# A change to a kernel

A Trainium2 kernel in Tile. Each change is traced through the code before it is run; then its result is given, and at the end why.

## The inputs

From the reference program:

~~~python
D_MODEL = 1024
BATCH = 1
SEQ = 1024
DEPTH = 1
N_META = 16
CHUNK = 128
META_PAD = CHUNK - N_META
RET_HEADS = 4
RET_DK = 128
RET_DV = 256
ATT_HEADS = 8
ATT_GROUPS = 2
ATT_HD = 128
WINDOW = 128
ROPE_THETA = 10000.0
EPS = 1e-6
NEG_INF = -1e30
RET_QK = RET_HEADS * RET_DK
RET_V = RET_HEADS * RET_DV
ATT_Q = ATT_HEADS * ATT_HD
ATT_KV = ATT_GROUPS * ATT_HD
IN_SPLIT = (RET_QK, RET_QK, RET_V, RET_V, ATT_Q, ATT_KV, ATT_KV, ATT_Q, D_MODEL, D_MODEL)
D_IN = 2 * RET_QK + 2 * RET_V + 2 * ATT_Q + 2 * ATT_KV + 2 * D_MODEL
kernel_name = "hybrid_retention_swa_encoder_block"
_drawn_inputs = setup_inputs
def setup_inputs(seed: int = 0) -> dict:
    key = jax.random.key(seed)
    ks = jax.random.split(key, 12)
    f32 = jnp.float32
    nrm = jax.random.normal
    base_decay = jnp.log(2.0 ** (5.0 + jnp.arange(RET_HEADS, dtype=f32)) - 1.0)
    return {
        "x": nrm(ks[0], (BATCH, SEQ, D_MODEL), f32),
        "meta_tokens": nrm(ks[1], (N_META, D_MODEL), f32),
        "pre_norm_w": 1.0 + 0.02 * nrm(ks[2], (DEPTH, D_MODEL), f32),
        "w_in": nrm(ks[3], (DEPTH, D_MODEL, D_IN), f32) * D_MODEL ** -0.5,
        "ret_decay_fwd": base_decay[None] + 0.1 * nrm(ks[4], (DEPTH, RET_HEADS), f32),
        "ret_decay_bwd": base_decay[None] + 0.1 * nrm(ks[5], (DEPTH, RET_HEADS), f32),
        "ret_norm_w": 1.0 + 0.02 * nrm(ks[6], (DEPTH, RET_V), f32),
        "w_ret_branch": nrm(ks[7], (DEPTH, RET_V, D_MODEL), f32) * RET_V ** -0.5,
        "attn_sink": 0.5 * nrm(ks[8], (DEPTH, ATT_HEADS), f32),
        "w_attn_branch": nrm(ks[9], (DEPTH, ATT_Q, D_MODEL), f32) * ATT_Q ** -0.5,
        "w_out": nrm(ks[10], (DEPTH, D_MODEL, D_MODEL), f32) * D_MODEL ** -0.5,
        "post_norm_w": 1.0 + 0.02 * nrm(ks[11], (DEPTH, D_MODEL), f32),
    }
def setup_inputs(seed=0):
    import zlib
    import numpy as np
    out = dict(_drawn_inputs(seed))
    spreads = {}
    factors = {}
    for name, (base, spread) in spreads.items():
        noise = np.random.default_rng([zlib.crc32(name.encode()), seed]).standard_normal(out[name].shape)
        drawn = base * np.exp(spread * noise) if base else spread * noise
        out[name] = __import__('jax').numpy.asarray(drawn.astype(out[name].dtype))
    for name, factor in factors.items():
        out[name] = (out[name] * factor).astype(out[name].dtype)
    return out
~~~

## The kernel

This version passes the check below. Parts that the changes do not touch are left out, as marked.

~~~python
from contextlib import ExitStack
import concourse.bass as bass
import concourse.tile as tile
from concourse import mybir
from concourse._compat import with_exitstack
F32 = mybir.dt.float32
R = mybir.dt.float32r
AF = mybir.ActivationFunctionType
ALU = mybir.AluOpType
D = 1024
SEQ = 1024
NM = 16
T = NM + SEQ
P = 128
KT = D // P
NB = SEQ // P
# ... lines 17 to 23 left out
N_GATE = 3
# ... lines 25 to 28 left out
def cols(c):
    return (0, NM) if c == 0 else (NM + P * (c - 1), NM + P * c)
@with_exitstack
def block_kernel(ctx: ExitStack, tc: tile.TileContext, xT, x, w_in, w_rb, w_ab, w_out, vecs, dec, sink,
                 post_w, rope, tab, out):
    nc = tc.nc
    PSUM = bass.MemoryType.PSUM
    keep = ctx.enter_context(tc.tile_pool(name="keep", bufs=1))
    w_stack = ExitStack()
    wp = w_stack.enter_context(tc.tile_pool(name="wp", bufs=1, side="right"))
    ps_stack = ExitStack()
    ps = ps_stack.enter_context(tc.tile_pool(name="ps", bufs=1, space=PSUM))
    dram = ctx.enter_context(tc.tile_pool(name="dram", bufs=1, space=bass.MemoryType.DRAM))
    def pj(name):
        return ps.tile([P, 512], F32, tag="pj", bufs=3, name=name)
    def p1(name):
        return ps.tile([P, 512], F32, tag="p1", bufs=2, name=name)
    def p2(name):
        return ps.tile([P, 512], F32, tag="p2", bufs=2, name=name)
    def p3(name):
        return ps.tile([P, 512], F32, tag="p3", bufs=1, name=name)
    oTr_d = dram.tile([KT, P, SEQ], F32, tag="oTr", name="oTr_d")
    oTa_d = dram.tile([KT, P, SEQ], F32, tag="oTa", name="oTa_d")
# ... lines 52 to 61 stand in the diff
        nc.vector.tensor_tensor(o, i, hi.bitcast(F32), ALU.subtract)
    ident = keep.tile([P, P], F32, name="ident")
    vec = keep.tile([P, 2 * KT], F32, name="vec")
    sinkc = keep.tile([P, 8], F32, name="sinkc")
    nsink = keep.tile([P, 8], F32, name="nsink")
    dtab = keep.tile([P, 28], F32, name="dtab")
    rcol = keep.tile([P, 9], F32, name="rcol")
    rbc = keep.tile([P, T], F32, name="rbc")
    rnw = keep.tile([P, KT], F32, name="rnw")
    mhalf = keep.tile([P, 16], F32, name="mhalf")
    nc.vector.memset(mhalf, -0.5)
    def load_w(src, u, act=False):
        hi, lo = [], []
        for s in range(2):
            raw = keep.tile([P, 4, 256], F32, tag="wr", bufs=2, name=f"wr{u}_{s}")
            nc.sync.dma_start(raw, src[u, :, 4 * s:4 * s + 4, :])
            h = wp.tile([P, 4, 256], R, tag="wh", bufs=4, name=f"wh{u}_{s}")
            l = wp.tile([P, 4, 256], R, tag="wl", bufs=4, name=f"wl{u}_{s}")
            if act:
                nc.scalar.copy(h, raw)
            else:
                pool_hi(h, raw)
            dve_lo(l, raw, h)
            hi.append(h)
            lo.append(l)
        return (lambda k, a, b: hi[k // 4][:, k % 4, a:b]), (lambda k, a, b: lo[k // 4][:, k % 4, a:b])
    big = [[keep.tile([P, 4, T], R, name=f"big{i}_{s}") for i in range(2)] for s in range(2)]
    xh = [big[0][k // 4][:, k % 4] for k in range(KT)]
    xl = [big[1][k // 4][:, k % 4] for k in range(KT)]
    def proj(w, m0, a, b, name):
        wh, wl = w
        t = pj(name)
        for k in range(KT):
            mm3(t[:, 0:b - a], wh(k, m0, m0 + P), wl(k, m0, m0 + P), xh[k][:, a:b], xl[k][:, a:b],
                k == 0, k == KT - 1)
        return t
    def projT(w, c, name):
# ... lines 99 to 101 left out
        for k in range(KT):
            mm3(t[0:b - a, 0:256], xh[k][:, a:b], xl[k][:, a:b], wh(k, 0, 256), wl(k, 0, 256), k == 0, k == KT - 1)
# ... lines 104 to 106 left out
    cr = ra.tile([P, T], F32, name="cr")
    sr = ra.tile([P, T], F32, name="sr")
    def rope_evac(t, a, b, o, nm):
        n = b - a
        m1 = ra.tile([P, 512], F32, tag="m1", bufs=2, name=f"m1_{nm}")
        m2 = ra.tile([P, 512], F32, tag="m2", bufs=2, name=f"m2_{nm}")
# ... lines 113 to 115 left out
        nc.gpsimd.tensor_tensor(o[:, 0:n], m1[:, 0:n], m2[:, 0:n], ALU.add)
# ... lines 117 to 127 left out
    def decays():
# ... lines 129 to 135 left out
        g.tensor_scalar(e2, e, 2.0, 1.0, op0=ALU.add, op1=ALU.mult)
# ... lines 137 to 139 left out
        g.tensor_scalar(acc, ss, 1.0 / 17, 1.0 / 15, op0=ALU.mult, op1=ALU.add)
# ... lines 141 to 163 left out
    with tc.tile_pool(name="setup", bufs=1, reuse_waits="tile") as st:
# ... lines 165 to 169 left out
        for i in range(2):
            raws.append(keep.tile([P, 4, 256], F32, tag="wr", bufs=2, name=f"wr0_{i}"))
            for j, lst in enumerate(wt):
                lst.append(wp.tile([P, 4, 256], R, tag="wl" if j else "wh", bufs=4, name=f"w0_{i}_{j}"))
        def w0_part(k0, k1):
            v = tuple(t[k0 // 4][:, k0 % 4:k0 % 4 + k1 - k0] for t in (raws, wt[0], wt[1]))
            nc.sync.dma_start(v[0], w_in[U_QK, :, k0:k1, :])
            if k0 == 4:
                nc.scalar.copy(v[1], v[0])
            else:
                pool_hi(v[1], v[0])
            dve_lo(v[2], v[0], v[1])
        w0_part(0, 1)
        nc.sync.dma_start(xr[0][:, 0:528], xT[0, :, 0:528])
        nc.sync.dma_start(xr[0][:, 528:T], xT[0, :, 528:T])
        w0_part(1, 2)
        nc.sync.dma_start(xr[1], xT[1])
        w0_part(2, 4)
        nc.sync.dma_start(xr[2], xT[2])
        nc.sync.dma_start(tabt, tab[:, MW:])
        nc.sync.dma_start(xr[3], xT[3])
        w0_part(4, 8)
        nc.sync.dma_start(xr[4], xT[4])
        nc.sync.dma_start(xr[5], xT[5])
        nc.sync.dma_start(xr[6], xT[6])
        nc.sync.dma_start(xr[7], xT[7])
# ... lines 196 to 201 left out
        def qk0_mm(k):
            for m0, a, b, o in outs:
                mm3(o[:, 0:b - a], w0[0](k, m0, m0 + P), w0[1](k, m0, m0 + P), xh[k][:, a:b], xl[k][:, a:b],
                    k == 0, k == KT - 1)
# ... lines 206 to 208 left out
        for k in range(KT):
            t = xr[k]
            parts = [(0, 528), (528, T)] if k == 0 else [(0, T)]
            for a, b in parts:
                nc.scalar.activation(xh[k][:, a:b], t[:, a:b], AF.Copy, scale=vec[:, k:k + 1])
                nc.vector.scalar_tensor_tensor(xl[k][:, a:b], t[:, a:b], vec[:, k:k + 1], xh[k][:, a:b].bitcast(F32),
                                               op0=ALU.mult, op1=ALU.subtract)
            if k < KT - 1:
                qk0_mm(k)
            q_ = st.tile([P, T], F32, tag="sq" if k else "sq0", bufs=4 if k else 1, name=f"sq{k}")
            nc.scalar.activation(q_, t, AF.Square)
            if k in (0, SQ2):
                sq.append(q_)
            else:
                (nc.gpsimd if k > SQ2 else nc.vector).tensor_tensor(sq[-1], sq[-1], q_, ALU.add)
# ... lines 224 to 229 left out
    nc.vector.tensor_scalar(ms[0:NM, 0:1], pms[0:NM, 0:1], 1.0 / D, EPS, op0=ALU.mult, op1=ALU.add)
    nc.vector.tensor_scalar(ms[:, 1:9], pms[:, 1:9], 1.0 / D, EPS, op0=ALU.mult, op1=ALU.add)
    nc.gpsimd.tensor_tensor(rcol, ms, mhalf[:, 0:9], ALU.pow)
    qk0_mm(KT - 1)
    nc.vector.tensor_copy(ident, tabt[:, 0:P])
    wv0 = load_w(w_in, U_V, act=True)
    pv0[0] = projT(wv0, 0, "pv0_0")
    for g, cs in enumerate(((0, 1, 2), (3, 4, 5, 6), (7, 8))):
        t = p1(f"rb{g}")
        base = cols(cs[0])[0]
        for c in cs:
            a, b = cols(c)
            n = b - a
            rw = ra.tile([P, P], F32, tag="rw", bufs=3, name=f"rw{c}")
            nc.scalar.copy(rw[0:n], rcol[0:n, c:c + 1].to_broadcast([n, P]))
            nc.tensor.matmul(t[:, a - base:b - base], rw[0:n], ident[0:n, 0:n], start=True, stop=True)
        nc.scalar.copy(rbc[:, base:b], t[:, 0:b - base])
        nc.vector.tensor_tensor(cr[:, base:b], cr[:, base:b], rbc[:, base:b], ALU.mult)
        nc.vector.tensor_tensor(sr[:, base:b], sr[:, base:b], rbc[:, base:b], ALU.mult)
    decay_table((0,))
# ... lines 250 to 256 stand in the diff
    def kdb(h):
        return dtab[:, 4 + h:5 + h]
    def qdf(h):
        return dtab[:, 8 + h:9 + h]
    def qdb(h):
        return dtab[:, 12 + h:13 + h]
    def cdf(h):
        return dtab[:, 20 + h:21 + h]
    def cdb(h):
        return dtab[:, 24 + h:25 + h]
    r_stack = ExitStack()
    rp = r_stack.enter_context(tc.tile_pool(name="rp", bufs=1, reuse_waits="tile"))
    def evac_qk0():
        q, kt = [], ra.tile([P, 4, 272], F32, tag="kp", bufs=2, name="kr0")
        qk[0] = (q, kt)
        for i, (m0, a, b, t) in enumerate(outs[2:] + outs[:2]):
            if m0:
                o = kt[:, i]
            else:
                o = ra.tile([P, 512], F32, tag="q", bufs=6, name=f"qr0_{i}")
                q.append(o)
            rope_evac(t, a, b, o, f"qk0_{i}")
    def gen_qk(h):
        w = load_w(w_in, U_QK + h)
# ... lines 281 to 286 left out
        for i, (a, b) in enumerate(HALVES):
# ... lines 288 to 290 left out
            q.append(o)
            yield
    pend = []
    def retention(h, fill):
        q, kt = qk[h]
        qh, ql = [], []
        for i in range(2):
            a = rp.tile([P, 512], R, tag="qh", bufs=2, name=f"qh{h}_{i}")
            b = rp.tile([P, 512], R, tag="ql", bufs=2, name=f"ql{h}_{i}")
            qh.append(a)
            ql.append(b)
        wv = wv0 if h == 0 else load_w(w_in, U_V + h)
# ... lines 303 to 308 left out
        def ksl(c):
            if c == 0:
                return kt[:, 0, 0:NM]
            i = (c - 1) // 2
            o = P * ((c - 1) % 2) + (NM if i == 0 else 0)
            return kt[:, i, o:o + P]
        def stage1(c):
            n = NM if c == 0 else P
            pv = pv0.pop(c) if h == 0 and c in pv0 else projT(wv, c, f"pv{h}_{c}")
            vh = rp.tile([P, 256], R, tag="vh", bufs=4, name=f"vh{h}_{c}")
            vl = rp.tile([P, 256], R, tag="vl", bufs=4, name=f"vl{h}_{c}")
            nc.scalar.activation(vh[0:n], pv[0:n, 0:256], AF.Copy, scale=rcol[0:n, c:c + 1])
            nc.vector.scalar_tensor_tensor(vl[0:n], pv[0:n, 0:256], rcol[0:n, c:c + 1], vh[0:n].bitcast(F32),
                                           op0=ALU.mult, op1=ALU.subtract)
# ... lines 323 to 327 left out
            for d in ("f", "b"):
# ... lines 329 to 331 left out
                a = rp.tile([P, P], R, tag="kh" + d, bufs=2, name=f"kh{d}{h}_{c}")
                b = rp.tile([P, P], R, tag="kl" + d, bufs=2, name=f"kl{d}{h}_{c}")
                nc.scalar.activation(a[0:n], tr[0:n, 0:P], AF.Copy, scale=sc)
# ... lines 335 to 353 left out
        def stage2(c):
# ... lines 355 to 365 left out
            if "f" in kd:
                a, b = kd["f"]
                mm3(pk[:, 0:256], a[0:n], b[0:n], vh[0:n], vl[0:n], True, True)
                new = rp.tile([P, 256], F32, tag="S", bufs=2, name=f"Sf{h}_{c}")
# ... lines 370 to 393 left out
        def finish(c):
            o = op[c - 1]
            to = p1(f"to{h}_{c}")
            for e_ in range(2):
                nc.tensor.transpose(to[:, P * e_:P * e_ + P], o[:, P * e_:P * e_ + P], ident)
# ... lines 399 to 401 left out
            for e_ in range(2):
                nc.scalar.activation(ost[0][:, e_, w0:w0 + P], to[:, P * e_:P * e_ + P], AF.Copy,
                                     scale=rnw[:, 2 * h + e_:2 * h + e_ + 1])
            if c % 2 == 1:
                nc.sync.dma_start(
                    oTr_d[2 * h:2 * h + 2, :, P * (c - 1):P * (c + 1)].rearrange("e p t -> p e t"), ost[0])
        for c in range(NB, 0, -1):
            o = op[c - 1]
            if c > 1:
                nxt = kvb[c - 1]
                if c < NB:
                    nxt = rp.tile([P, 256], F32, tag="S", bufs=2, name=f"Sb{h}_{c}")
                    nc.vector.scalar_tensor_tensor(nxt, state["b"], cdb(h), kvb[c - 1], op0=ALU.mult, op1=ALU.add)
                state["b"] = nxt
                state["bs", c - 1] = split_state(nxt, f"b{h}_{c}")
            if c < NB:
                bh, bl = state["bs", c]
                pb = p3(f"pb{h}_{c}")
                mm3(pb[:, 0:256], qs(qh, c), qs(ql, c), bh, bl, True, True)
                nc.vector.scalar_tensor_tensor(o, pb[:, 0:256], qdb(h), o, op0=ALU.mult, op1=ALU.add)
# ... lines 422 to 426 left out
            nc.vector.tensor_scalar(rs, mv[:, 1:2], EPS, None, op0=ALU.add)
            nc.gpsimd.tensor_tensor(rs, rs, mhalf[:, 0:1], ALU.pow)
            nc.vector.tensor_scalar(o, o, mv[:, 0:1], rs, op0=ALU.subtract, op1=ALU.mult)
# ... lines 430 to 448 left out
    def gen_aq(hp, i):
        if not i:
            wq[hp] = load_w(w_in, U_AQ + hp)
            aq[hp] = {}
        a, b = HALVES[i]
        for e_ in range(2):
            t = proj(wq[hp], P * e_, a, b, f"paq{hp}_{i}{e_}")
            o = ra.tile([P, 512], F32, tag="q", bufs=6, name=f"aq{hp}_{i}{e_}")
            rope_evac(t, a, b, o, f"aq{hp}_{i}{e_}")
            aq[hp][e_, i] = o
# ... lines 459 to 461 left out
    def gen_ak(g):
        if not wak:
            wak.append(load_w(w_in, U_AK))
        kh, kl = (ra.tile([P, 4, 272], R, tag="kp", bufs=2, name=f"kT{s}{g}") for s in "hl")
        kT[g] = (kh, kl)
        for i, (a, b) in enumerate(PIECES):
            t = proj(wak[0], P * g, a, b, f"pak{g}_{i}")
            o = ra.tile([P, 272], F32, tag="ak", bufs=2, name=f"akr{g}_{i}")
            rope_evac(t, a, b, o, f"ak{g}_{i}")
            s = NM if i == 0 else 0
            nc.scalar.copy(kh[:, i, 0:256], o[:, s:s + 256])
            dve_lo(kl[:, i, 0:256], o[:, s:s + 256], kh[:, i, 0:256])
            if i == 0:
                for j in range(4):
# ... lines 476 to 481 stand in the diff
            for e_ in range(2):
                t = proj(w, P * e_, a, b, f"pgt{u}_{a}{e_}")
                o = ra.tile([P, 512], F32, tag="m1", bufs=2, name=f"gt{u}_{a}{e_}")
                nc.vector.tensor_tensor(o, t, rbc[:, a:b], ALU.mult)
                nc.sync.dma_start(tg_d[2 * u + e_, :, a - NM:b - NM], o)
                yield
    evac_qk0()
    for h in range(NH):
        fill, drain = filler([*([gen_qk(h + 1)] if h < 3 else [gen_ak(0), gen_aq(0, 0), gen_gate(7)])])
        retention(h, fill)
        drain()
    while pend:
        pend.pop(0)()
# ... lines 495 to 498 left out
    vm = ap.tile([P, 256], R, name="vm")
    pm = [ap.tile([P, 256], R, name=f"pm{i}") for i in range(2)]
    for t in (vm, pm[0], pm[1]):
        nc.vector.memset(t.bitcast(F32), 0.0)
    def gen_av():
        w = load_w(w_in, U_AV)
        for c in range(9):
            t = projT(w, c, f"pav{c}")
            if c == 0:
                mt = ap.tile([NM, 256], F32, name="vmt")
                nc.scalar.activation(mt, t[0:NM, 0:256], AF.Copy, scale=rcol[0:NM, 0:1])
                nc.vector.tensor_copy(vm[0:NM], mt)
                nc.vector.tensor_copy(vm[32:32 + NM], mt)
                dve_lo(vm[64:64 + NM], mt, vm[0:NM])
            else:
                nc.scalar.activation(vraw[:, c - 1], t[:, 0:256], AF.Copy, scale=rcol[:, c:c + 1])
            if c % 2 == 0:
                yield
    def attention(hp, fill):
        g = hp // 2
# ... lines 519 to 521 left out
        oa = [None]
        st1, st2 = {}, {}
        def vsplit(b):
            a_ = ap.tile([P, P], R, tag="vh", bufs=4, name=f"vh{hp}_{b}")
            b_ = ap.tile([P, P], R, tag="vl", bufs=4, name=f"vl{hp}_{b}")
            s = vraw[:, b, P * g:P * g + P]
            nc.scalar.copy(a_, s)
            dve_lo(b_, s, a_)
            vs[b] = (a_, b_)
        def stage1(n):
# ... lines 532 to 546 left out
            i, o0 = n // 4, P * (n % 4)
            nm_ = ap.tile([P, 2], F32, tag="nm", bufs=3, name=f"nm{hp}_{n}")
            den = ap.tile([P, 2], F32, tag="den", bufs=3, name=f"den{hp}_{n}")
            es = ap.tile([P, 2], F32, tag="es", bufs=3, name=f"es{hp}_{n}")
            pt = []
            for e_ in range(2):
                hd = 2 * hp + e_
                qr = aq[hp][e_, i][:, o0:o0 + P]
                a_ = ap.tile([P, P], R, tag="qh", bufs=3, name=f"aqh{hd}_{n}")
                b_ = ap.tile([P, P], R, tag="ql", bufs=3, name=f"aql{hd}_{n}")
                pool_hi(a_, qr)
                dve_lo(b_, qr, a_)
                s = p2(f"ps{hd}_{n}")
                mm3(s[:, 0:wid], a_, b_, kh[:, start:start + wid], kl[:, start:start + wid], True, True)
                p = ap.tile([P, 400], F32, tag="p", bufs=4, name=f"p{hd}_{n}")
                nc.vector.tensor_tensor_reduce(p[:, 0:wid], s[:, 0:wid], mask[:, mo:mo + wid], -SCALE,
                                               nsink[:, hd:hd + 1], ALU.add, ALU.min, nm_[:, e_:e_ + 1])
                nc.scalar.activation(p[:, 0:wid], p[:, 0:wid], AF.Exp, scale=-1.0, bias=nm_[:, e_:e_ + 1],
                                     accum_out=den[:, e_:e_ + 1])
                pt.append(p)
            nc.vector.tensor_tensor(es, nm_, sinkc[:, 2 * hp:2 * hp + 2], ALU.add)
            nc.scalar.activation(es, es, AF.Exp)
            nc.vector.tensor_tensor(den, den, es, ALU.add)
            nc.vector.reciprocal(den, den)
            for e_ in range(2):
                nc.gpsimd.tensor_scalar(pt[e_][:, 0:wid], pt[e_][:, 0:wid], den[:, e_:e_ + 1], 1.0, op0=ALU.mult,
                                        op1=ALU.mult)
            st1[n] = (pt, blocks, moff)
        def stage2(n):
            pt, blocks, moff = st1.pop(n)
            t1 = p1(f"pt1_{hp}_{n}")
            for j in range(2):
                for e_ in range(2):
                    o = blocks[j][1]
                    nc.tensor.transpose(t1[:, 256 * j + P * e_:256 * j + P * e_ + P], pt[e_][:, o:o + P], ident)
            t2 = p1(f"pt2_{hp}_{n}")
            for e_ in range(2):
                nc.tensor.transpose(t2[0:NM, P * e_:P * e_ + P], pt[e_][:, moff:moff + NM], ident)
            if len(blocks) > 2:
                for e_ in range(2):
                    o = blocks[2][1]
                    nc.tensor.transpose(t2[:, 256 + P * e_:256 + P * e_ + P], pt[e_][:, o:o + P], ident)
            ah = ap.tile([P, 512], R, tag="pah", bufs=2, name=f"pah{hp}_{n}")
            al = ap.tile([P, 512], R, tag="pal", bufs=2, name=f"pal{hp}_{n}")
            nc.scalar.copy(ah, t1)
            dve_lo(al, t1, ah)
            m = pm[n % 2]
            nc.scalar.copy(m[0:NM], t2[0:NM, 0:256])
            nc.scalar.copy(m[64:64 + NM], t2[0:NM, 0:256])
            dve_lo(m[32:32 + NM], t2[0:NM, 0:256], m[0:NM])
            bl = []
            for j in range(2):
                bl.append((blocks[j][0], ah[:, 256 * j:256 * j + 256], al[:, 256 * j:256 * j + 256]))
            if len(blocks) > 2:
                bh_ = ap.tile([P, 256], R, tag="pbh", bufs=1, name=f"pbh{hp}_{n}")
                bl_ = ap.tile([P, 256], R, tag="pbl", bufs=1, name=f"pbl{hp}_{n}")
                nc.scalar.copy(bh_, t2[:, 256:512])
                dve_lo(bl_, t2[:, 256:512], bh_)
                bl.append((blocks[2][0], bh_, bl_))
            st2[n] = (bl, m)
        def stage3(n):
            bl, m = st2.pop(n)
            po = p3(f"po{hp}_{n}")
            for j, (b, h_, l_) in enumerate(bl):
                mm3(po[:, 0:256], vs[b][0], vs[b][1], h_, l_, j == 0, False)
            nc.tensor.matmul(po[:, 0:256], vm[0:80, P * g:P * g + P], m[0:80], start=False, stop=True)
# ... lines 613 to 620 stand in the diff
        stage1(0)
        for n in range(NB):
            if n < NB - 1:
                stage1(n + 1)
            stage2(n)
            if n in FILL_A:
                fill(2 if hp == 3 else 1)
            stage3(n)
    for _ in gen_av():
        pass
    def fills(hp):
        l = [gen_aq(hp, 1)]
        if hp == 2:
            l.insert(0, gen_ak(1))
        if hp < 3:
            l.append(gen_aq(hp + 1, 0))
        else:
            l += [gen_gate(6), gen_gate(5)]
        return l
    del wak[:]
    for hp in range(4):
        fill, drain = filler(fills(hp))
        if hp == 2:
# ... lines 644 to 649 stand in the diff
    ps_stack.close()
    y_stack = ExitStack()
    ps = y_stack.enter_context(tc.tile_pool(name="ps7", bufs=1, reuse_waits="tile", space=PSUM))
    lp = y_stack.enter_context(tc.tile_pool(name="lp", bufs=1, reuse_waits="tile", side="right"))
    yp = y_stack.enter_context(tc.tile_pool(name="yp", bufs=1, reuse_waits="tile"))
    gp = y_stack.enter_context(tc.tile_pool(name="gp", bufs=1, reuse_waits="tile"))
    yt = y_stack.enter_context(tc.tile_pool(name="yt", bufs=1, reuse_waits="tile"))
    half = [slice(NM, NM + 512), slice(NM + 512, T)]
    B = {"B11": [big[s][0][:, :, half[0]] for s in range(2)], "T1": [big[s][0][:, :, half[1]] for s in range(2)],
         "B21": [big[s][1][:, :, half[0]] for s in range(2)], "B22": [big[s][1][:, :, half[1]] for s in range(2)]}
    for n in ("T2", "T3", "T4"):
        B[n] = [yt.tile([P, 4, 512], R, name=f"{n}{s}")[:, :, :] for s in range(2)]
    PROD = {1: ("A11", "B11"), 2: ("A12", "B21"), 3: ("S4", "B22"), 4: ("A22", "T4"), 5: ("S1", "T1"),
            6: ("S2", "T2"), 7: ("S3", "T3")}
    free = list(range(8))
    last = "o", 3, 4
    sub, mul, add = ALU.subtract, ALU.mult, ALU.add
    def stage(name):
        return gp.tile([P, 512], F32, tag="sg", bufs=7, name=name)
    def gtile(name):
        return gp.tile([P, 512], F32, tag="g", bufs=6, name=name)
    def split_b(n, k, src):
        h, l = B[n]
# ... lines 673 to 680 stand in the diff
            i, j = int(n[1]) - 1, int(n[2]) - 1
            if (u, j) not in self.raw:
                self.load(self.raw_tile(u, j), u, j)
            return self.raw[u, j][:, :, P * i:P * i + P]
        def raw_tile(self, u, j):
# ... lines 686 to 730 stand in the diff
            o = self.u[u]["u3"]
            for a in (0, 256):
                bank = free.pop(0)
                t = ps.tile([P, 512], F32, tag=f"b{bank}", name=f"b{self.nm}{u}_{p}_{a}")
                s = slice(a, a + 256)
                for k in range(4):
                    mm3(t[:, 0:256], h[:, k], l[:, k], bh[:, k, s], bl[:, k, s], k == 0, k == 3)
# ... lines 738 to 785 stand in the diff
                    split_b(n, k, part(i, j, k, n))
# ... lines 787 to 813 stand in the diff
            i += len(ph.seq)
            if src:
                hooks.update({i + j: f for j, f in refill(ph.nm, src).items()})
        n = 0
        for i, (ph, u, p) in enumerate(jobs):
            while n < min(i + LEAD, len(jobs)):
# ... lines 820 to 825 stand in the diff
    def w_loader(src, u0=None):
        def load(t, u, j):
            nc.sync.dma_start(t, src[u0[u] if u0 else u, :, 4 * j:4 * j + 4, :])
        return load
    def act_src(d):
# ... lines 831 to 873 stand in the diff
                nc.scalar.activation(g, g, AF.Tanh, scale=0.5)
# ... lines 875 to 891 stand in the diff
    def o_head():
        nc.sync.dma_start(pw, post_w.partition_broadcast(P))
# ... lines 894 to 900 stand in the diff
        s = slice(512 * j, 512 * j + 512)
        if r not in rows:
            xt = None
            if u == 3:
                xt = (yp if i else keep).tile([P, 4, 256], F32, tag="wr", bufs=2, name=f"xres{r}")
                xt = xt.rearrange("p a b -> p (a b)")
                nc.sync.dma_start(xt, x[P * r:P * r + P])
            rows[r] = (gp.tile([P, 3], F32, tag="ms2", bufs=4, name=f"ms2_{r}"), [], xt, [])
        m2, parts, xt, _ = rows[r]
        if xt is None:
            xt = gtile(f"xres{r}_{j}")
            nc.sync.dma_start(xt, x[P * r:P * r + P, s])
# ... lines 913 to 920 stand in the diff
        m1 = rows[r][3]
        jk = gtile(f"jk{r}_{c}")
        nc.scalar.activation(jk[:, 0:o.shape[1]], o, AF.Square, accum_out=m2[:, c:c + 1])
        if not m1:
            m1.append(gp.tile([P, 1], F32, tag="ms1", bufs=4, name=f"ms1_{r}"))
            nc.vector.tensor_scalar(m1[0], m2[:, c:c + 1], 0.25 / D, EPS, op0=ALU.mult, op1=ALU.add)
        else:
            nc.vector.scalar_tensor_tensor(m1[0], m2[:, c:c + 1], 0.25 / D, m1[0], op0=ALU.mult, op1=ALU.add)
    def o_out(r):
        m2, parts, _, (m1,) = rows[r]
        nc.gpsimd.tensor_tensor(m1, m1, mhalf[:, 0:1], ALU.pow)
        for s, o, xt in parts:
            nc.vector.scalar_tensor_tensor(o, o, m1, xt, op0=ALU.mult, op1=ALU.add)
            nc.sync.dma_start(out[P * r:P * r + P, s], o)
    def o_tail(o, a):
        m2, parts, xt, _ = rows[3]
        s = slice(a, a + 256)
        square(3, m2, 2 * (a // 256), o[:, s])
        nc.vector.tensor_tensor(o[:, s], o[:, s], pw[:, s], ALU.mult)
# ... lines 940 to 953 stand in the diff
    f = np.float32
    half = 64
    inv = (f(10000.0) ** (-np.arange(half, dtype=f) * f(2.0) / f(128.0))).astype(f)
    pos = np.arange(T, dtype=f)
    ang = pos[:, None] * inv[None, :]
    c, s = np.cos(ang).T.astype(f), np.sin(ang).T.astype(f)
    rope = np.stack([np.concatenate([c, c], 0), np.concatenate([s, -s], 0)])
    j = np.arange(P)
    prev = np.where(j[None, :] >= j[:, None], 0.0, -1e30)
    nxt = np.where(j[None, :] <= j[:, None], 0.0, -1e30)
    z = np.zeros((P, 144))
    rel = j[None, :] - j[:, None]
    idx = np.stack([127 - j, j, j + 1, 128 - j, np.maximum(15 - j, 0)], 1)
    tab = np.concatenate([prev, z, nxt, z[:, :16], np.eye(P), np.maximum(rel, 0), np.maximum(-rel, 0), idx], 1)
    return np.ascontiguousarray(rope), np.ascontiguousarray(tab.astype(f))
def arrange(inputs):
# ... lines 970 to 972 left out
    def units(w, order):
        n = w.shape[1]
        w = w.reshape(KT, P, n // P, P)[:, :, order]
        return con(w.reshape(KT, P, n // 256, 256).transpose(2, 1, 0, 3))
# ... lines 977 to 983 left out
    return {
        "xT": con(np.concatenate([meta, x], 0).T.reshape(KT, P, T)),
        "x": con(x),
        "w_in": units(i["w_in"][0], order),
        "w_rb": units(i["w_ret_branch"][0], nat),
        "w_ab": units(i["w_attn_branch"][0], nat),
        "w_out": con(i["w_out"][0].reshape(KT, P, D)),
        "vecs": con(np.concatenate([i["pre_norm_w"][0].reshape(KT, P).T, i["ret_norm_w"][0].reshape(KT, P).T], 1)),
# ... lines 992 to 997 left out
_OUT = ((SEQ, D), "float32")
def kernel(**inputs):
# ... lines 1000 to 1004 left out
    for name, a in arrange(inputs).items():
        arrays[f"in_{name}_dram"] = a
        args.append(nc.dram_tensor(f"in_{name}_dram", a.shape, mybir.dt.from_np(a.dtype), kind="ExternalInput").ap())
    args.append(nc.dram_tensor("out_0_dram", _OUT[0], mybir.dt.from_np(np.dtype(_OUT[1])), kind="ExternalOutput").ap())
# ... lines 1009 to 1011 left out
    return r.results[0]["out_0_dram"].reshape(1, SEQ, D)
~~~

## The check

Each version is built for the chip and then run in the instruction-level simulator with its race detector on. The run must end, and the outputs must be finite and agree with the reference within bounds. A version can fail by a data race, a semaphore race, a deadlock, NaN or inf, wrong values, a read of memory that it has not written, or a refusal by the build. The simulator fills memory that was never written with NaN and refuses most reads of bytes that still belong to an earlier tile. Tile gives a tile its slot at its first write; tiles of one tag take their slots in the order in which the code first writes them, while other ready work may be reordered; a deadlock over slots is found when the kernel is built.

## Change 1, to the kernel above

~~~diff
--- before.py
+++ after.py
@@ -52,10 +52,12 @@
     mr_d = dram.tile([KT, P, SEQ], F32, tag="mr", name="mr_d")
     mx_d = dram.tile([KT, P, SEQ], F32, tag="mx", name="mx_d")
     tg_d = dram.tile([2 * KT, P, SEQ], F32, tag="tg", name="tg_d")
-    def mm3(o, ah, al, bh, bl, first, last):
-        nc.tensor.matmul(o, ah, bh, start=first, stop=False)
-        nc.tensor.matmul(o, al, bh, start=False, stop=False)
-        nc.tensor.matmul(o, ah, bl, start=False, stop=last)
+    xn_d = dram.tile([KT, P, SEQ], F32, tag="xn", name="xn_d")
+    def mm3(o, ah, al, bh, bl, first, last, free_group=False):
+        kw = {"skip_group_check": True} if free_group else {}
+        nc.tensor.matmul(o, ah, bh, start=first, stop=False, **kw)
+        nc.tensor.matmul(o, al, bh, start=False, stop=False, **kw)
+        nc.tensor.matmul(o, ah, bl, start=False, stop=last, **kw)
     def pool_hi(o, i):
         nc.gpsimd.tensor_scalar(o, i, 1.0, 1.0, op0=ALU.mult, op1=ALU.mult)
     def dve_lo(o, i, hi):
@@ -250,7 +252,7 @@
     nc.sync.dma_start(sinkc, sink.partition_broadcast(P))
     nc.sync.dma_start(mask, tab[:, 0:MW])
     nc.vector.tensor_scalar(nsink, sinkc, -1.0, None, op0=ALU.mult)
-    nc.vector.tensor_scalar(rnw, vec[:, KT:2 * KT], 0.5, None, op0=ALU.mult)
+    nc.vector.tensor_copy(rnw, vec[:, KT:2 * KT])
     def kdf(h, c, n):
         j = 16 + h if c == 0 else h
         return dtab[0:n, j:j + 1]
@@ -476,6 +478,11 @@
                     nc.scalar.copy(kh[:, j, 256:272], o[:, 0:NM])
                     dve_lo(kl[:, j, 256:272], o[:, 0:NM], kh[:, j, 256:272])
             yield
+    def norm_x(k):
+        t = keep.tile([P, 4, 256], F32, tag="wr", bufs=2, name=f"xn{k}").rearrange("p a b -> p (a b)")
+        nc.sync.dma_start(t, xT[k, :, NM:T])
+        nc.vector.scalar_tensor_tensor(t, t, vec[:, k:k + 1], rbc[:, NM:T], op0=ALU.mult, op1=ALU.mult)
+        nc.sync.dma_start(xn_d[k], t)
     def gen_gate(u):
         w = load_w(w_in, U_GR + u)
         for a, b in HALVES:
@@ -613,8 +620,7 @@
             if n % 2 == 0:
                 oa[0] = ap.tile([P, 2, 256], F32, tag="oa", bufs=3, name=f"oa{hp}_{n}")
             o0 = P * (n % 2)
-            nc.scalar.activation(oa[0][:, :, o0:o0 + P], po[:, 0:256].rearrange("p (e t) -> p e t", e=2), AF.Copy,
-                                 scale=0.5)
+            nc.scalar.copy(oa[0][:, :, o0:o0 + P], po[:, 0:256].rearrange("p (e t) -> p e t", e=2))
             if n % 2:
                 nc.sync.dma_start(
                     oTa_d[2 * hp:2 * hp + 2, :, P * (n - 1):P * (n + 1)].rearrange("e p t -> p e t"), oa[0])
@@ -644,6 +650,8 @@
             fill(4)
         attention(hp, fill)
         drain()
+        norm_x(2 * hp)
+        norm_x(2 * hp + 1)
     a_stack.close()
     ra_stack.close()
     w_stack.close()
@@ -673,8 +681,8 @@
         nc.scalar.copy(h[:, k], src)
         dve_lo(l[:, k], src, h[:, k])
     class Phase:
-        def __init__(self, nm, seq, load, post):
-            self.nm, self.seq, self.load, self.post = nm, seq, load, post
+        def __init__(self, nm, seq, load, post, apart=()):
+            self.nm, self.seq, self.load, self.post, self.apart = nm, seq, load, post, apart
             self.raw, self.s, self.ops, self.u = {}, {}, {}, {}
             self.cur = None
         def block(self, u, n):
@@ -686,45 +694,49 @@
             t = (yp if u % 2 else keep).tile([P, 4, 256], F32, tag="wr", bufs=2, name=f"wr{self.nm}{u}_{j}")
             self.raw[u, j] = t
             return t
-        def source(self, u, n):
-            if n[0] == "A":
-                return self.block(u, n)
-            if (u, n) not in self.s:
-                l, r, op = {"S1": ("A21", "A22", ALU.add), "S2": ("S1", "A11", ALU.subtract),
-                            "S3": ("A11", "A21", ALU.subtract), "S4": ("A12", "S2", ALU.subtract)}[n]
-                l, r = self.source(u, l), self.source(u, r)
-                t = yp.tile([P, 4, P], F32, tag="st", bufs=3, name=f"st{self.nm}{u}{n}")
-                nc.gpsimd.tensor_tensor(t, l, r, op)
-                self.s[u, n] = t
-            return self.s[u, n]
+        def split(self, u, p, src):
+            h, l = (lp.tile([P, 4, P], R, tag=t, bufs=LEAD, name=f"{t}{self.nm}{u}_{p}") for t in ("lh", "ll"))
+            nc.scalar.copy(h, src)
+            dve_lo(l, src, h)
+            self.ops[u, p] = h, l
         def prepare(self, u, p):
             if self.cur is not None and u // 2 != self.cur:
                 self.raw = {}
             self.cur = u // 2
-            src = self.source(u, PROD[p][0])
-            h, l = (lp.tile([P, 4, P], R, tag=t, bufs=LEAD, name=f"{t}{self.nm}{u}_{p}") for t in ("lh", "ll"))
-            nc.scalar.copy(h, src)
-            dve_lo(l, src, h)
-            self.ops[u, p] = h, l
-            if p == 3 and (u, 5) not in self.ops:
-                del self.s[u, "S1"], self.s[u, "S2"]
+            g = nc.gpsimd.tensor_tensor
+            if p in (1, 2, 4):
+                self.split(u, p, self.block(u, PROD[p][0]))
+            elif p == 7:
+                t = yp.tile([P, 4, P], F32, tag="st", bufs=3, name=f"st{self.nm}{u}S3")
+                g(t, self.block(u, "A11"), self.block(u, "A21"), sub)
+                self.split(u, 7, t)
+            elif p == 5:
+                t = self.s[u] = yp.tile([P, 4, P], F32, tag="st", bufs=3, name=f"st{self.nm}{u}S")
+                g(t, self.block(u, "A21"), self.block(u, "A22"), add)
+                self.split(u, 5, t)
+                g(t, t, self.block(u, "A11"), sub)
+            elif p == 6:
+                t = self.s[u]
+                self.split(u, 6, t)
+                g(t, self.block(u, "A12"), t, sub)
+            else:
+                self.split(u, 3, self.s.pop(u))
         def product(self, u, p):
             if (self.nm, u, p) == last:
                 return self.last_product(u, p)
-            bank = free.pop(0)
-            t = ps.tile([P, 512], F32, tag=f"b{bank}", name=f"b{self.nm}{u}_{p}")
+            st = self.u.setdefault(u, {})
+            at = {1: "X", 6: "X", 7: "W" if u in self.apart else "X", 5: "Y", 3: "Y", 2: "Z",
+                  4: "W" if u in self.apart else "X"}[p]
+            new = at not in st
+            if new:
+                bank = free.pop(0)
+                st[at] = ps.tile([P, 512], F32, tag=f"b{bank}", name=f"b{self.nm}{u}_{p}"), bank
+            t = st[at][0]
             h, l = self.ops.pop((u, p))
             bh, bl = B[PROD[p][1]]
             for k in range(4):
-                mm3(t, h[:, k], l[:, k], bh[:, k], bl[:, k], k == 0, k == 3)
-            st = self.u.setdefault(u, {})
-            if p in (1, 5):
-                st[p] = yp.tile([P, 512], F32, tag=f"c{p}", bufs=2, name=f"c{p}{self.nm}{u}")
-                nc.scalar.copy(st[p], t)
-                free.append(bank)
-            else:
-                st[p] = (t, bank)
-            self.combine(u, st)
+                mm3(t, h[:, k], l[:, k], bh[:, k], bl[:, k], new and k == 0, k == 3, True)
+            self.combine(u, p, st)
         def last_product(self, u, p):
             h, l = self.ops.pop((u, p))
             bh, bl = B[PROD[p][1]]
@@ -738,48 +750,57 @@
                 with tc.high_priority(200):
                     nc.vector.tensor_tensor(o[:, s], o[:, s], t[:, 0:256], ALU.add)
                     o_tail(o, a)
-        def combine(self, u, st):
-            def ready(name, *need):
-                return name not in st and all(n in st for n in need)
+        def combine(self, u, p, st):
             def new(tag):
                 return yp.tile([P, 512], F32, tag=tag, bufs=2, name=f"{tag}{self.nm}{u}")
-            def add(name, o, i, p):
-                t, bank = st[p]
-                nc.vector.tensor_tensor(o, i, t, ALU.add)
-                free.append(bank)
-                st[name] = o
-            if ready("u2", 1, 6):
-                add("u2", new("u2"), st[1], 6)
-            if ready("c11", "u2", 2):
-                add("c11", st[1], st[1], 2)
-                self.post(u, 0, 0, st["c11"])
-            if ready("u3", "u2", 7):
-                add("u3", new("u3"), st["u2"], 7)
-            if ready("u5", "u3", 5):
-                st["u5"] = st["u2"]
-                eng = nc.vector if (self.nm, u) == ("o", 3) else nc.gpsimd
-                eng.tensor_tensor(st["u5"], st["u2"], st[5], ALU.add)
-                eng.tensor_tensor(st[5], st["u3"], st[5], ALU.add)
-                self.post(u, 1, 1, st[5])
-            if ready("c12", "u5", 3):
-                add("c12", st["u5"], st["u5"], 3)
-                self.post(u, 0, 1, st["c12"])
-            if ready("c21", "u5", 4):
-                add("c21", st["u3"], st["u3"], 4)
-                self.post(u, 1, 0, st["c21"])
+            def copy(tag):
+                st[tag] = new(tag)
+                nc.scalar.copy(st[tag], st["X"][0])
+            def plus(o, i, at):
+                nc.vector.tensor_tensor(o, i, st[at][0], add)
+                return o
+            def done(at):
+                free.append(st[at][1])
+            apart = u in self.apart
+            if p == 1:
+                copy("c1")
+            elif p == 2:
+                self.post(u, 0, 0, plus(st["c1"], st["c1"], "Z"))
+                done("Z")
+            elif p == 6:
+                copy("u2")
+                if apart:
+                    done("X")
+                    st["u3"] = plus(new("u3"), st["u2"], "W")
+            elif p == 7 and not apart:
+                copy("u3")
+                if (self.nm, u) == last[:2]:
+                    done("X")
+            elif p == 3:
+                self.post(u, 0, 1, plus(new("c5") if apart else st["u2"], st["u2"], "Y"))
+                done("Y")
+            elif p == 4 and apart:
+                self.post(u, 1, 0, plus(st["u2"], st["u2"], "W"))
+                done("W")
+            elif p == 4:
+                self.post(u, 1, 0, st["X"][0], new("c5"))
+                done("X")
+            if "u3" in st and "Y" in st and "c22" not in st:
+                st["c22"] = plus(new("c5") if (self.nm, u) == last[:2] else st["u3"], st["u3"], "Y")
+                self.post(u, 1, 1, st["c22"])
     LEAD = 6
-    ORDER = (1, 5, 7, 6, 3, 4, 2)
-    def sequence(n, head=ORDER):
+    ORDER = (1, 5, 6, 2, 7, 4, 3)
+    def sequence(n):
         if n % 2:
-            l = sequence(n - 1, head)
-            return l[:14] + [(n - 1, p) for p in ORDER] + l[14:]
-        return [(u + e_, p) for u in range(0, n, 2) for p in (ORDER if u else head) for e_ in range(2)]
+            l, o = sequence(n - 1), [(n - 1, p) for p in ORDER]
+            return l[:14] + o[:5] + l[14:15] + o[5:] + l[15:]
+        return [(u + e_, p) for u in range(0, n, 2) for p in ORDER for e_ in range(2)]
     def refill(nm, src):
+        t2 = {}
         def part(i, j, k, n):
             t = stage(f"{nm}{n}{k}")
             src(t, 4 * i + k, j)
             return t
-        t2, dve, pool = {}, nc.vector, nc.gpsimd
         def plain(n, i, j):
             def f():
                 for k in range(4):
@@ -787,27 +808,31 @@
             return f
         def t1():
             for k in range(4):
-                t = part(0, 1, k, "T1")
-                dve.tensor_tensor(t, t, part(0, 0, k, "T1y"), sub)
-                split_b("T1", k, t)
+                t2[k] = part(0, 1, k, "T1")
+                nc.vector.tensor_tensor(t2[k], t2[k], part(0, 0, k, "T1y"), sub)
+                split_b("T1", k, t2[k])
+        def t2_():
+            for k in range(4):
+                nc.vector.tensor_tensor(t2[k], part(1, 1, k, "T2y"), t2[k], sub)
+                split_b("T2", k, t2[k])
+        def b21_t4(both):
+            def f():
+                for k in range(4):
+                    t = part(1, 0, k, "B21")
+                    split_b("B21", k, t)
+                    nc.vector.tensor_tensor(t2[k], t, t2[k], sub)
+            return f
+        def t4():
+            for k in range(4):
+                split_b("T4", k, t2[k])
         def t3():
             for k in range(4):
-                t = t2[k] = part(1, 1, k, "T3")
-                pool.tensor_tensor(t, t, part(0, 1, k, "T3y"), sub)
+                t = part(1, 1, k, "T3")
+                nc.gpsimd.tensor_tensor(t, t, part(0, 1, k, "T3y"), sub)
                 split_b("T3", k, t)
-        def t2_():
-            for k in range(4):
-                t = t2[k]
-                pool.tensor_tensor(t, t, part(0, 0, k, "T2y"), add)
-                split_b("T2", k, t)
-        def t4():
-            for k in range(4):
-                t = part(1, 0, k, "T4")
-                dve.tensor_tensor(t, t, t2[k], sub)
-                split_b("T4", k, t)
-        return {-13: plain("B11", 0, 0), -11: t1, -9: t3, -7: t2_, -5: plain("B22", 1, 1), -3: t4,
-                -1: plain("B21", 1, 0)}
-    def run(phases):
+        return {-13: plain("B11", 0, 0), -11: t1, -9: t2_, -7: b21_t4(True), -5: t3, -3: t4,
+                -1: plain("B22", 1, 1)}
+    def run(phases, first):
         jobs = [(ph, u, p) for ph, _ in phases for u, p in ph.seq]
         hooks, i = {}, 0
         for ph, src in phases:
@@ -820,6 +845,8 @@
                 q, u_, p_ = jobs[n]
                 q.prepare(u_, p_)
                 n += 1
+                if first:
+                    first.pop(0)()
             ph.product(u, p)
             if i in hooks:
                 hooks[i]()
@@ -831,43 +858,23 @@
         def src(o, k, j):
             nc.sync.dma_start(o, d[k, :, 512 * j:512 * j + 512])
         return src
-    z_last = [u for u, _ in sequence(16 - N_GATE)[-2:]]
-    def z_post(u, i, j, o):
+    def z_post(u, i, j, o, to=None):
         s = slice(512 * j, 512 * j + 512)
-        eng = nc.vector if u in z_last else nc.gpsimd
-        eng.tensor_tensor(o, o, rbc[:, half[j]], mul)
+        to = o if to is None else to
         if u >= 8:
-            nc.scalar.activation(o, o, AF.Tanh, scale=0.5)
-            nc.sync.dma_start(tg_d[2 * (u - 8) + i, :, s], o)
+            nc.scalar.activation(to, o, AF.Tanh, scale=0.5)
+            nc.sync.dma_start(tg_d[2 * (u - 8) + i, :, s], to)
             return
         d = (oTr_d if u < 4 else oTa_d)[2 * (u % 4) + i, :, s]
-        v, t = gtile(f"v{u}{i}{j}"), gtile(f"t{u}{i}{j}")
+        v = gtile(f"v{u}{i}{j}")
         nc.sync.dma_start(v, d)
-        nc.scalar.activation(t, o, AF.Tanh, scale=0.5)
-        nc.vector.scalar_tensor_tensor(o, t, 1.0, o, op0=add, op1=mul)
-        nc.vector.tensor_tensor(o, o, v, mul)
-        nc.sync.dma_start(d, o)
-    for k in range(4):
-        pw0, pw1 = vec[:, k:k + 1], vec[:, 4 + k:5 + k]
-        q = {}
-        for i, j in ((0, 0), (0, 1), (1, 1), (1, 0)):
-            q[i, j] = stage(f"xq{k}{i}{j}")
-            nc.sync.dma_start(q[i, j], xT[4 * i + k, :, half[j]])
-        for j in range(2):
-            nc.scalar.activation(q[0, j], q[0, j], AF.Copy, scale=pw0)
-        nc.vector.tensor_tensor(q[0, 0], q[0, 1], q[0, 0], sub)
-        split_b("T1", k, q[0, 0])
-        for j in (1, 0):
-            nc.gpsimd.tensor_scalar(q[1, j], q[1, j], pw1, 1.0, op0=mul, op1=mul)
-        nc.gpsimd.tensor_tensor(q[0, 1], q[1, 1], q[0, 1], sub)
-        split_b("T3", k, q[0, 1])
-        nc.vector.tensor_tensor(q[1, 1], q[1, 1], q[0, 0], sub)
-        split_b("T2", k, q[1, 1])
-        nc.gpsimd.tensor_tensor(q[1, 0], q[1, 0], q[1, 1], sub)
-        split_b("T4", k, q[1, 0])
+        nc.scalar.activation(to, o, AF.Silu)
+        nc.vector.tensor_tensor(to, to, v, mul)
+        nc.sync.dma_start(d, to)
     def y_post(br):
-        def post(u, i, j, o):
+        def post(u, i, j, o, to=None):
             s = slice(512 * j, 512 * j + 512)
+            to = o if to is None else to
             g = gtile(f"tg{br}_{u}{i}{j}")
             nc.sync.dma_start(g, tg_d[KT * br + 2 * u + i, :, s])
             if br and u >= 4 - N_GATE:
@@ -875,17 +882,17 @@
             if br:
                 m = gtile(f"mr{u}{i}{j}")
                 nc.sync.dma_start(m, mr_d[2 * u + i, :, s])
-            nc.vector.scalar_tensor_tensor(o, g, 1.0, o, op0=ALU.add, op1=ALU.mult)
+            nc.vector.scalar_tensor_tensor(to, g, 1.0, o, op0=ALU.add, op1=ALU.mult)
             if br and j and u > 1:
                 for b in range(2):
                     if (b, 1) not in ph_o.raw:
                         ph_o.raw_tile(b, 1)
                     v = slice(256 * b, 256 * b + 256)
-                    nc.gpsimd.tensor_tensor(ph_o.raw[b, 1][:, 2 * (u - 2) + i, :], o[:, v], m[:, v], ALU.add)
+                    nc.gpsimd.tensor_tensor(ph_o.raw[b, 1][:, 2 * (u - 2) + i, :], to[:, v], m[:, v], ALU.add)
                 return
             if br:
-                nc.gpsimd.tensor_tensor(o, o, m, ALU.add)
-            nc.sync.dma_start((mx_d if br else mr_d)[2 * u + i, :, s], o)
+                nc.gpsimd.tensor_tensor(to, to, m, ALU.add)
+            nc.sync.dma_start((mx_d if br else mr_d)[2 * u + i, :, s], to)
         return post
     pw = rbc[:, 0:D]
     rows = {}
@@ -894,7 +901,7 @@
         nc.vector.tensor_scalar(pw, pw, 0.5, None, op0=mul)
     def o_load(t, u, j):
         nc.sync.dma_start(t, mx_d[4 * j:4 * j + 4, :, 256 * (u ^ 2):256 * (u ^ 2) + 256].rearrange("k p t -> p k t"))
-    def o_post(u, i, j, o):
+    def o_post(u, i, j, o, to=None):
         if not rows:
             o_head()
         r = 2 * (u ^ 2) + i
@@ -913,8 +920,10 @@
         else:
             xt = xt[:, s]
         square(r, m2, j, o)
-        nc.gpsimd.tensor_tensor(o, o, pw[:, s], ALU.mult)
-        parts.append((s, o, xt))
+        eng = nc.gpsimd if to is None else nc.vector
+        to = o if to is None else to
+        eng.tensor_tensor(to, o, pw[:, s], ALU.mult)
+        parts.append((s, to, xt))
         if len(parts) == 2:
             o_out(r)
     def square(r, m2, c, o):
@@ -940,14 +949,16 @@
         if a:
             parts.append((slice(0, 512), o, xt[:, 0:512]))
             o_out(3)
-    seq = [(u, p) for p in (1, 7, 5, 6, 3, 4, 2) for u in (0, 1)]
-    seq += [(2, p) for p in (1, 7, 6, 5, 3, 4, 2)] + [(3, p) for p in (1, 6, 7, 5, 3, 2, 4)]
+    seq = [(u, p) for p in (1, 7, 5, 6, 2, 3, 4) for u in (0, 1)]
+    seq += [(2, 1), (2, 5), (3, 1), (2, 6), (3, 5), (2, 2), (2, 7), (3, 6), (2, 4), (2, 3), (3, 7), (3, 2), (3, 3),
+            (3, 4)]
     gates = [U_G + u for u in range(4)] + [U_AG + u for u in range(4)] + [U_GR + u for u in range(8)]
-    ph_o = Phase("o", seq, o_load, o_post)
-    run([(Phase("z", sequence(16 - N_GATE, (1, 3, 2, 5, 7, 6, 4)), w_loader(w_in, gates), z_post), act_src(oTr_d)),
+    ph_o = Phase("o", seq, o_load, o_post, apart=(0, 1))
+    first = refill("x", act_src(xn_d))
+    run([(Phase("z", sequence(16 - N_GATE), w_loader(w_in, gates), z_post), act_src(oTr_d)),
          (Phase("r", sequence(4), w_loader(w_rb), y_post(0)), act_src(oTa_d)),
          (Phase("a", sequence(4), w_loader(w_ab), y_post(1)), act_src(w_out)),
-         (ph_o, None)])
+         (ph_o, None)], [first[j] for j in sorted(first)])
     y_stack.close()
 def _constants():
     import numpy as np
~~~

### Trace

1. Inventory by hunk.
- `mm3`: gains `skip_group_check`. `xn_d`: new DRAM tile.
- `rnw`: the 0.5 goes, now a copy. Attention output: the 0.5 goes, now `nc.scalar.copy`.
- `norm_x(k)`: tag `wr` in `keep`, writes `xn_d[k]`. It is called twice per `hp`.
- `Phase`: new `apart`, `split` and `prepare`. One `st` tile per unit carries S1, S2, S4.
- `product`/`combine`: banks keyed X, Y, Z, W, accumulated in PSUM. SBUF tags are c1, u2, u3, c5.
- `ORDER` becomes `(1, 5, 6, 2, 7, 4, 3)`, and `sequence` and the `refill` order change.
- `run(phases, first)`: the x refill is interleaved with prepares.
- `z_post`, `y_post`, `o_post`: take `to`. `z_post` uses Silu.
- `seq` for phase o changes, with `apart=(0, 1)`.

2. Scale. Before: `0.5*v` times `o*(1+tanh(o/2))`, which is v·o·sigmoid(o). After: `AF.Silu` times unhalved `v`, the same product. `rbc` no longer multiplies in `z_post`, because `norm_x` computes xT·vec·rbc over columns NM:T. `rbc` is complete before attention, and `pw = rbc[:, 0:D]` is written only at `o_head`. All eight k run (2·hp and 2·hp+1, hp 0..3). This closes.

3. Right-hand operands. `t1`: t2 = B12−B11. `t2_`: B22−T1 = T2. `b21_t4`: B21−T2, which is T4 in the sign that `combine` adds. `t3`: B22−B12. The algebra holds. Last 14 jobs of a phase: p=1 at −14,−13; 5 at −12,−11; 6 at −10,−9; 2 at −8,−7; 7 at −6,−5; 4 at −4,−3; 3 at −2,−1. Hooks run after products −13 (B11), −11 (T1), −9 (T2), −7 (B21), −5 (T3), −3 (T4), −1 (B22), each just after the last user. Initially `first` holds seven closures. Six run in the prepares at i=0, and B22 runs at i=1 before any p=3. Each operand is written before its first product.

4. Left-hand operands. p=5 forms A21+A22, splits it, then subtracts A11. p=6 splits that S2 and forms A12−S2. p=3 pops it. Every sequence has 5, 6, 3 in that order. At most two held `st` tiles and one S3 are live against `bufs=3`. This closes.

5. Could an accumulation lose its partial sum? X starts with p=1 and `start=True`. p=6 reuses X with `new` false, so no matmul carries start. The Trainium skill's PSUM page says that a matmul without `first_mm` adds where the bit is set, and that Scalar and Vector accesses leave bits alone. Each tile is a full bank and stays out of `free` until `done`, so no other start clears it. X passes through P1, U2, U3, C21. Y is P5 when c22 is formed at p=7, then P5+P3 at p=3. The sums are right.

6. `apart` units 0,1 in o: order 1,7,5,6,2,3,4. W=P7, u3=u2+W at p=6, c22=u3+P5, c12=u2+Y, and at p=4 u2+W = P1+P6+P7+P4 = C21. For unit 3, X is released at p=7, c22 goes to a separate `c5`, and `last_product` finds `u3` intact. Correct.

7. Does `free.pop(0)` ever find an empty list? A normal pair holds X,Y twice, plus Z: five. The apart pair holds X,W,Y twice: six, then X is released at p=6 before Z. Eight exist. It does not run dry.

8. `sequence(13)`: after 14 jobs of units 0,1 come (12: 1,5,6,2,7), (2,1), (12: 4,3), (3,1), and so on. `cur` changes clear `raw`. (12,4) reloads raw[12,1], and (2,5) reloads raw[2,0]. These are fresh tiles of `wr` and no older handle is read afterwards, so the cost is only extra DMA. Unit 12 needs nothing else from `raw` at p=3.

9. Operands in PSUM: `post(u, 1, 0, st["X"][0], new("c5"))`. In `z_post` ScalarE reads it. In `y_post` VectorE reads one PSUM input `o` with `g` in SBUF, and GpSimd then sees `to`. `o_post` selects VectorE when `to` is given. No GpSimd instruction gets PSUM.

10. Phase a hands data to phase o without DRAM: for `br and j and u > 1`, the post writes `ph_o.raw[b, 1][:, 2 * (u - 2) + i, :]`. Are all four rows written before o reads them? The writers: c22 (i=1) at p=7, giving rows 1 and 3 for u=2,3; c12 (i=0) at p=3, giving rows 0 and 2. With `sequence(4)` the last six jobs of a, N being the index of o's first job, are N−6 (2,7), N−5 (3,7), N−4 (2,4), N−3 (3,4), N−2 (2,3), N−1 (3,3). Row 2 is written only in the post of job N−1.

11. The reader. `while n < min(i + LEAD, len(jobs))` with `LEAD = 6` prepares jobs 0..5 at i=0 and job i+5 afterwards, before `ph.product(u, p)`. o's `seq` begins (0,1),(1,1),(0,7),(1,7),(0,5),(1,5). Hence i=N−5 prepares (0,1), N−4 (1,1), N−3 (0,7), N−2 (1,7), N−1 (0,5).
- p=1 and p=7 read only A11, A21, that is raw[·,0], loaded from `mx_d[0:4]`. Its writers are units 0,1 of a, which are earlier.
- (0,5) executes `g(t, self.block(u, "A21"), self.block(u, "A22"), add)`. A22 is `raw[0, 1][:, :, 128:256]`, all four rows.
- The key (0,1) already exists from the post at N−6, so `if (u, j) not in self.raw` does not load it.

12. At i=N−1 this read is emitted before product (3,3), so rows 0, 1 and 3 are written and row 2 is not. Could a dependency repair it? The row-2 write follows the read in code, so Tile sees a write after a read and keeps the write later. No earlier writer of row 2 of this tile exists. Its slot is one of two `wr` slots in `keep`, last used by raw tiles of phase a, so the bytes belong to an earlier tile.

13. Compared with the old order `(1, 5, 7, 6, 3, 4, 2)`: p=3 stood at N−6,N−5, so all rows were ready before (0,5). The new order moved p=3 last while o still starts 1,7,5. The `wr` slots themselves do not block: a's unit 2 last uses raw[2,1] for (2,4), prepared at i=N−9, before the first write of `ph_o.raw[0, 1]` at N−6. No slot cycle is visible.

14. Weighing: the arithmetic, the banks and the refills hold. One fault is certain on every schedule, since it lies in code order: GpSimd reads row 2 of `ph_o.raw[0, 1]` before phase a's final c12 post writes it. The simulator should refuse the read of bytes still held as an earlier tile's, ahead of any output comparison.

Verdict before the run: it reads memory that it has not written, or goes out of bounds (chance of passing: 4 in 100).

### Result

The version read memory that it had not written, or went out of bounds.

~~~text
RuntimeError: Attempt to read data for sbuf tensor wro0_1_11619 (id: 2122) accessed memory that's potentially conflicting with
  - wra2_0_11205 (line 694, id: 2042)
~~~

## Trying a fix

Steps 10 to 12 found this: `wro0_1` is `ph_o.raw[0, 1]`, read by job (0,5), and its unwritten row 2 still belongs to `wra2_0`, allocated on line 694. The repair puts p=3 before p=4 in `ORDER` and exchanges the B22 and T4 hooks, since each hook must follow its operand's last user.

~~~diff
--- before.py
+++ after.py
@@ -790,5 +790,5 @@
                 self.post(u, 1, 1, st["c22"])
     LEAD = 6
-    ORDER = (1, 5, 6, 2, 7, 4, 3)
+    ORDER = (1, 5, 6, 2, 7, 3, 4)
     def sequence(n):
         if n % 2:
@@ -831,6 +831,6 @@
                 nc.gpsimd.tensor_tensor(t, t, part(0, 1, k, "T3y"), sub)
                 split_b("T3", k, t)
-        return {-13: plain("B11", 0, 0), -11: t1, -9: t2_, -7: b21_t4(True), -5: t3, -3: t4,
-                -1: plain("B22", 1, 1)}
+        return {-13: plain("B11", 0, 0), -11: t1, -9: t2_, -7: b21_t4(True), -5: t3, -3: plain("B22", 1, 1),
+                -1: t4}
     def run(phases, first):
         jobs = [(ph, u, p) for ph, _ in phases for u, p in ph.seq]
~~~

The last c12 post moves to N−3, ahead of the (0,5) read at N−1; p=4 posts reach phase o only through `mx_d`. c12 uses Y and C21 uses X, so their exchange keeps the sums. The four `t2` tiles now live through B22's four loads, leaving three of seven `sg` slots, as during `t3`. A hidden slot cycle or value fault in phase o, not yet run, is the main risk. Chance of passing: 83 in 100.

The patched version passed the check.

The run confirms that with p=3 before p=4 and the two hooks exchanged the check passes; the patched version was not run on a chip. It cures the fault, because every row write now precedes the whole-tile read in code order, so Tile keeps that read after the writes. It gives up the late place of p=3, and the `t2` tiles live through B22's loads. `LEAD = 5` would also move (0,5) to trip N. The hook exchange was not tested alone.

## Why change 1 failed

The rule that decides is that a tile's bytes must be written before they are read in code order, since Tile sees a later write only as one to keep after the read. It comes from the code and the message. The old `ORDER` protected the passing kernel with p=3 at N−6 and N−5. A chip would be harmed too (not run): no wait orders this read after the later write, so GpSimd would add another tile's bytes into S1.

The trace in hindsight. Steps 10 to 12 decided it, and they hold. The recount agrees: at i=N−1 the lookahead bound is i+6 = N+5, so job N+4 is the newest one prepared. Step 13 holds as well in its comparison with the old order.

The PSUM accumulation, refill signs and Silu scaling of steps 2 to 9 were not settled by the failing run. The patched version keeps that code apart from the 3/4 order and its hooks, and passes.

To carry over. When a change reorders the products of a phase that hands SBUF rows directly to the next phase, compare the job index of the last row's write with the trip in which the lookahead prepares the first reader of the whole tile, remembering that prepares are emitted before that trip's product.
